# A change to a kernel

A Trainium2 kernel in Tile for eight cores. Each change is traced through the code before it is run; then its result is given, and at the end why.

## The inputs

From the reference program:

~~~python
D_MODEL = 1024
BATCH = 1
SEQ = 512
DEPTH = 1
CHUNK = 64
GDN_HEADS = 4
GDN_DK = 128
GDN_DV = 128
CONV_W = 4
GLA_HEADS = 4
GLA_DK = 64
GLA_DV = 128
GLA_RANK = 16
GLA_NORMALIZER = 16.0
HGRN_HEADS = 4
HGRN_EXPAND = 128
HGRN_DV = 128
LB_FLOOR = 1e-30
N_EXPERTS = 16
N_GROUPS = 4
EXPERTS_PER_GROUP = N_EXPERTS // N_GROUPS
TOP_K = 2
D_FF = 256
ALPHA = (2.0 * DEPTH) ** 0.25
BETA = (8.0 * DEPTH) ** -0.25
LN_EPS = 1e-5
RMS_EPS = 1e-6
GDN_QK = GDN_HEADS * GDN_DK
GDN_V = GDN_HEADS * GDN_DV
GLA_QK = GLA_HEADS * GLA_DK
GLA_V = GLA_HEADS * GLA_DV
HGRN_QK = HGRN_HEADS * HGRN_EXPAND
HGRN_V = HGRN_HEADS * HGRN_DV
SPLIT_SIZES = (GDN_QK, GDN_QK, GDN_V, GDN_HEADS, GDN_HEADS, GDN_V,
               GLA_QK, GLA_QK, GLA_V, GLA_RANK, GLA_V,
               HGRN_QK, HGRN_QK, HGRN_V, HGRN_V,
               D_MODEL, D_MODEL, D_MODEL)
SPLIT_POINTS = tuple(int(v) for v in np.cumsum(SPLIT_SIZES)[:-1])
IN_WIDTH = int(sum(SPLIT_SIZES))
~~~

The reference program's inputs, by name, type and shape, before any split over the cores:

~~~text
x: bfloat16 [1, 512, 1024]
ln0_g: bfloat16 [1024]
ln0_b: bfloat16 [1024]
w_in: bfloat16 [1, 1024, 8728]
gdn_conv: bfloat16 [1, 4, 1536]
gdn_a_log: bfloat16 [1, 4]
gdn_dt_bias: bfloat16 [1, 4]
gdn_norm: bfloat16 [1, 128]
gla_w2: bfloat16 [1, 16, 256]
gla_b2: bfloat16 [1, 256]
gla_norm: bfloat16 [1, 128]
hgrn_lb_logits: bfloat16 [1, 512]
hgrn_norm: bfloat16 [1, 128]
w_br_a: bfloat16 [1, 512, 1024]
w_br_b: bfloat16 [1, 512, 1024]
w_br_c: bfloat16 [1, 512, 1024]
w_out: bfloat16 [1, 1024, 1024]
ln1_g: bfloat16 [1, 1024]
ln1_b: bfloat16 [1, 1024]
w_router: bfloat16 [1024, 16]
router_bias: bfloat16 [16]
w_gate: bfloat16 [1, 16, 1024, 256]
w_up: bfloat16 [1, 16, 1024, 256]
w_down: bfloat16 [1, 16, 256, 1024]
ln2_g: bfloat16 [1, 1024]
ln2_b: bfloat16 [1, 1024]
~~~

## The kernel

This version passes the check below. Parts that the changes do not touch are left out, as marked.

~~~python
from contextlib import contextmanager
import numpy as np
import ml_dtypes
import concourse.bass as bass
from concourse import mybir
from concourse.libnrt import PhysicalAddress, get_dma_mask_from_physical, logical_to_physical_core_id
BF = mybir.dt.bfloat16
F32 = mybir.dt.float32
ACTF = mybir.ActivationFunctionType
OP = mybir.AluOpType
AX = mybir.AxisListType
ALL = ("core_a", "core_b", "hbm")
G8 = [list(range(8))]
ALPHA = 2.0 ** 0.25
LN_EPS = 1e-5
RMS_EPS = 1e-6
LB_FLOOR = 1e-30
DIAG_CLAMP = 38.0
A_Q, A_K, A_V, A_BETA, A_DT, A_G = 0, 512, 1024, 1536, 1540, 1544
B_Q, B_K, B_V, B_LR, B_G = 2056, 2312, 2568, 3080, 3096
C_Q, C_F, C_I, C_G, M_A = 3608, 4120, 4632, 5144, 5656
def input_shard_spec():
    return {"x": (None, ALL, None), "w_gate": (None, ALL, None, None),
            "w_up": (None, ALL, None, None), "w_down": (None, ALL, None, None)}
def _bf(a):
    return np.asarray(a, dtype=np.float32).astype(ml_dtypes.bfloat16)
def _masks():
    j = np.arange(128)[:, None]
    i = np.arange(128)[None, :]
    ident = (i == j)
    strict = (i > j)
    m8T = strict & (i // 8 == j // 8)
    m8 = (i < j) & (i // 8 == j // 8)
    offs = []
    for s in (16, 32, 64, 128):
        offs.append((i // s == j // s) & (j % s < s // 2) & (i % s >= s // 2))
    d16 = (i >= j) & (i // 16 == j // 16)
    selr = np.zeros((128, 4, 64))
    for t in range(4):
        for p in range(128):
            selr[p, t, 16 * t + p % 16] = 1
    cols = [strict, m8T, m8, *offs, d16]
    return np.concatenate([_bf(c) for c in cols] + [_bf(selr.reshape(128, 256))], axis=1)
def kernel(tc, ins, outs):
    nc = tc.nc
    sp = nc.sync
    pid = sp.partition_id()
    sel_arm = nc.partition_id()
    ctx = []
    def enter(c):
        ctx.append(c)
        return c.__enter__()
    P = enter(tc.sbuf_pool(name="sb", bufs=1))
    psum = {}
    pools = [P]
    def sb(shape, dt, name, tag=None):
        return pools[-1].tile(shape, dt, name=name, tag=tag or name)
    def pg(shape, name, dt=F32):
        return psum["g"].tile(shape, dt, name=name, tag="g")
    def pp(shape, name, dt=F32):
        return psum["p"].tile(shape, dt, name=name, tag="p")
    def pq(shape, name, dt=F32):
        return psum["q"].tile(shape, dt, name=name, tag="q")
    @contextmanager
    def scratch(name, g, p, q):
        with tc.sbuf_pool(name="sb" + name, bufs=1) as own, tc.psum_pool(name="pg" + name, bufs=g) as g_, \
                tc.psum_pool(name="pp" + name, bufs=p) as p_, tc.psum_pool(name="pq" + name, bufs=q) as q_:
            pools.append(own)
            psum.update(g=g_, p=p_, q=q_)
            yield
            pools.pop()
    V, S_, T, GP = nc.vector, nc.scalar, nc.tensor, nc.gpsimd
    NOSYNC = mybir.DependencyInfo(mybir.DependencyClass.NoSync, mybir.DependencyReason.DATA)
    SYNC = mybir.DependencyInfo(mybir.DependencyClass.Sync, mybir.DependencyReason.DATA)
    phases = [[] for _ in range(8)]
    heads = {}
    def restart():
        for n in range(8):
            phases[n] = []
        heads.clear()
    def act(out, in_, func, bias=0.0, scale=1.0, ph=1, **kw):
        r = S_.activation(out, in_, func, bias=bias, scale=scale, **kw)
        if ph in heads:
            tc.add_manual_dep(r.ins, heads[ph], NOSYNC, reason="act table order")
        elif ph:
            for n in phases[ph - 1]:
                tc.add_manual_dep(r.ins, n, NOSYNC, reason="act table order")
        phases[ph].append(r.ins.name)
        return r
    def table(name, ph):
        r = S_.preload_act_table_set(name)
        if ph:
            for n in phases[ph - 1]:
                tc.add_manual_dep(r.ins, n, NOSYNC, reason="act table order")
        phases[ph].append(r.ins.name)
        heads[ph] = r.ins.name
    NM = 8
    mk = nc.inline_tensor(_masks(), name="masks")
    id_d = nc.inline_tensor(_bf(np.eye(128)), name="identity")
    selE_d = nc.inline_tensor(_bf(np.repeat(np.eye(16)[:, :, None], 128, axis=2)), name="selE")
    pi = np.arange(128)
    comb = 0.5 * (pi[:, None] % 64 == pi[None, :] % 64)
    triu_d = nc.inline_tensor(np.concatenate([np.triu(np.ones((128, 128))), comb], axis=1).astype(np.float32), name="triu")
    resets = np.ones((128, 512), np.float32)
    resets[:, ::128] = 0
    rst_d = nc.inline_tensor(resets, name="rst")
    table("natural_log_exp_and_others", 0)
    xs = sb([64, 1024], BF, "xs")
    S_.dma_start(out=xs[:], in_=ins["x"][0])
    identb_t = sb([128, 128], BF, "identb")
    identb = identb_t[:]
    S_.dma_start(out=identb, in_=id_d[:])
    ln0g = sb([128, 8], BF, "ln0g")
    ln0b = sb([128, 8], BF, "ln0b")
    with nc.allow_non_contiguous_dma("small vectors"):
        S_.dma_start(out=ln0g[:], in_=ins["ln0_g"].rearrange("(k p) -> p k", p=128))
        S_.dma_start(out=ln0b[:], in_=ins["ln0_b"].rearrange("(k p) -> p k", p=128))
    w = ins["w_in"][0].rearrange("(k p) n -> p k n", p=128)
    W1 = sb([128, 8, 128], BF, "W1")
    off1 = A_K + pid * 128 + (pid // 4) * (C_F - A_K - 512)
    sp.dma_start(out=W1[:], in_=w[:, :, bass.ds(off1, 128)])
    masks = sb([128, NM * 128 + 256], BF, "masks")
    triu = sb([128, 256], F32, "triu")
    def M(n):
        return masks[:, n * 128:(n + 1) * 128]
    maskS, m8T, m8, off16, off32, off64, off128, d16 = [M(n) for n in range(NM)]
    selr = masks[:, NM * 128:].rearrange("p (t o) -> p t o", t=4)
    def bc4(m, n=4):
        return m.unsqueeze(1).to_broadcast([128, n, 128])
    snd = sb([128, 6, 512], BF, "snd")
    with tc.psum_pool(name="ppL", bufs=1) as pl:
        psum["p"] = pl
        wz = sb([128, 512], BF, "wz")
        V.memset(wz[:], 0.0)
        ps_wm = pl.tile([128, 512], F32, name="ps_wm", tag="w")
        for _ in range(11):
            T.matmul(ps_wm[:], wz[:, 0:128], wz[:], start=True, stop=True)
        ones_f = sb([128, 128], F32, "ones_f")
        V.memset(ones_f[:], 1.0)
        nhalf = sb([128, 64], F32, "nhalf")
        V.memset(nhalf[:], -0.5)
        epsc = sb([128, 1], F32, "epsc")
        V.memset(epsc[:], LN_EPS)
        epsa = sb([128, 1], F32, "epsa")
        V.memset(epsa[:], LN_EPS / ALPHA ** 2)
        epsr = sb([128, 1], F32, "epsr")
        V.memset(epsr[:], RMS_EPS)
        def bnstats(x_t, n, name):
            st = sb([64, 2, 6], F32, name + "st")
            for u in range(2):
                V.bn_stats(st[:, u, :], x_t[:, u * 512:(u + 1) * 512])
            mv = sb([64, 2], F32, name + "mv")
            V.bn_aggr(mv[:], st[:])
            return mv
        mv0 = bnstats(xs, 64, "ln0")
        rs0 = sb([64, 1], F32, "rs0")
        act(rs0[:], mv0[:, 1:2], ACTF.Ln, bias=epsc[0:64, :], ph=0)
        act(rs0[:], rs0[:], ACTF.Exp, scale=-0.5, ph=0)
        xn0 = sb([64, 1024], BF, "xn0")
        V.tensor_scalar(xn0[:], xs[:], mv0[:, 0:1], rs0[:], OP.subtract, OP.mult)
        g0f = sb([128, 8], F32, "g0f")
        b0f = sb([128, 8], F32, "b0f")
        GP.tensor_copy(g0f[:], ln0g[:])
        GP.tensor_copy(b0f[:], ln0b[:])
        identf = sb([128, 128], F32, "identf")
        V.tensor_copy(identf[:], identb)
        hTm = P.tile([128, 8, 64], BF, name="hTm", tag="hTm")
        pt0 = pp([128, 8, 64], "pt0", BF)
        for k in range(8):
            T.transpose(pt0[:, k, :], xn0[:, k * 128:(k + 1) * 128], identb[0:64, 0:64])
        for k in range(8):
            if k % 4 < 2:
                V.tensor_scalar(hTm[:, k, :], pt0[:, k, :], g0f[:, k:k + 1], b0f[:, k:k + 1], OP.mult, OP.add)
            else:
                hTm_w = act(hTm[:, k, :], pt0[:, k, :], ACTF.Identity, bias=b0f[:, k:k + 1], scale=g0f[:, k:k + 1], ph=0)
        def after_h(r):
            tc.add_manual_dep(r.ins, hTm_w.ins.name, SYNC, reason="exchange first")
            return r
    hT = sb([128, 8, 8, 64], BF, "hT")
    with tc.collective(replica_groups=G8, shared_outs=[hT[:]], sems=2) as cc:
        for i_ in range(2):
            half = hT[:, :, 4 * i_:4 * i_ + 4, :].rearrange("p r k t -> p r (k t)")
            inc = cc.remote_dma_broadcast_einops(half, hTm[:, 4 * i_:4 * i_ + 4, :].rearrange("p k t -> p (k t)"),
                                                 remote_sem=cc.sems[i_], repeat="R p f -> S p R f")
            cc.wait_inc(cc.sems[i_], inc, acquire=[half])
    wbr = sb([128, 3, 4, 1024], BF, "wbr")
    wo = sb([128, 8, 1024], BF, "wo")
    ln2r = sb([128, 2, 512], BF, "ln2r")
    ln1c = sb([128, 2, 8], BF, "ln1c")
    wr = sb([128, 8, 16], BF, "wr")
    rb = sb([64, 16], BF, "rb")
    selE = sb([16, 2, 128], BF, "selE")
    wg = sb([128, 2, 8, 256], BF, "wg")
    wu = sb([128, 2, 8, 256], BF, "wu")
    wd = sb([128, 4, 1024], BF, "wd")
    gn = sb([128, 3], BF, "gn")
    gnh = sb([128, 3], F32, "gnh")
    def load_gu(e):
        return [sp.dma_start(out=w_[:, e], in_=ins[nm][0, e].rearrange("(k p) f -> p k f", p=128)) for w_, nm in ((wg, "w_gate"), (wu, "w_up"))]
    def load2():
        with nc.allow_non_contiguous_dma("small"):
            for x_, nm in enumerate(("gdn_norm", "hgrn_norm", "gla_norm")):
                sp.dma_start(out=gn[:, x_:x_ + 1], in_=ins[nm][0].unsqueeze(1))
        for x_, nm in enumerate(("w_br_a", "w_br_c", "w_br_b")):
            sp.dma_start(out=wbr[:, x_], in_=ins[nm][0].rearrange("(h p) n -> p h n", p=128))
        wosrc = ins["w_out"][0].rearrange("(k p) n -> p k n", p=128)
        for k in range(0, 8, 2):
            sp.dma_start(out=wo[:, k:k + 2, :], in_=wosrc[:, k:k + 2, :])
        for i_, nm in enumerate(("ln2_g", "ln2_b")):
            for u in range(2):
                sp.dma_start(out=ln2r[64 * u:64 * u + 64, i_, :], in_=ins[nm][0, u * 512:(u + 1) * 512].unsqueeze(0).to_broadcast([64, 512]))
        with nc.allow_non_contiguous_dma("small"):
            sp.dma_start(out=ln1c[:, 0, :], in_=ins["ln1_g"][0].rearrange("(k p) -> p k", p=128))
            sp.dma_start(out=ln1c[:, 1, :], in_=ins["ln1_b"][0].rearrange("(k p) -> p k", p=128))
            sp.dma_start(out=wr[:], in_=ins["w_router"].rearrange("(k p) n -> p k n", p=128))
            sp.dma_start(out=rb[:], in_=ins["router_bias"][:].unsqueeze(0).to_broadcast([64, 16]))
            sp.dma_start(out=selE[:], in_=selE_d[:, bass.ds(2 * pid, 2), :])
        load_gu(0)
    def arm_gdn():
        h = pid % 4
        restart()
        W = sb([128, 8, 898], BF, "Wg")
        L_AQ, L_AV, L_AG, L_M, L_BD = 0, 128, 256, 384, 896
        cw = sb([128, 3, 4], BF, "cw")
        alog = sb([128, 2], BF, "alog")
        conv = ins["gdn_conv"][0].rearrange("k c -> c k")
        def ldw(loc, off, n):
            return sp.dma_start(out=W[:, :, loc:loc + n], in_=w[:, :, off])
        with nc.allow_non_contiguous_dma("column slices"):
            ldw(L_BD, bass.ds(A_BETA + h, 1), 1)
            ldw(L_BD + 1, bass.ds(A_DT + h, 1), 1)
            ldw(L_AQ, bass.ds(A_Q + h * 128, 128), 128)
            for x_, o_ in enumerate((512, 0, 1024)):
                sp.dma_start(out=cw[:, x_, :], in_=conv[bass.ds(o_ + h * 128, 128), :])
            sp.dma_start(out=alog[:, 0:1], in_=ins["gdn_a_log"][0, bass.ds(h, 1)].unsqueeze(0).to_broadcast([128, 1]))
            sp.dma_start(out=alog[:, 1:2], in_=ins["gdn_dt_bias"][0, bass.ds(h, 1)].unsqueeze(0).to_broadcast([128, 1]))
            after_h(sp.dma_start(out=triu[:], in_=triu_d[:]))
            after_h(sp.dma_start(out=masks[:], in_=mk[:]))
            after_h(ldw(L_AV, bass.ds(A_V + h * 128, 128), 128))
            after_h(ldw(L_AG, bass.ds(A_G + h * 128, 128), 128))
            after_h(ldw(L_M, bass.ds(M_A + h * 512, 512), 512))
        xs_ = [sb([128, 515], BF, n) for n in ("xk", "xq", "xv")]
        dw = sb([128, 3, 4, 128], BF, "dw")
        cwf = sb([128, 3, 4], F32, "cwf")
        kq2 = sb([128, 8, 128], BF, "kq2")
        v2 = sb([128, 4, 128], BF, "v2")
        for t_ in xs_:
            GP.memset(t_[:, 0:3], 0.0)
        def proj(ps, loc, ks_, wt_=W):
            for k in ks_:
                T.matmul(ps[:], wt_[:, k, loc:loc + 128], hT[:, :, k, :], start=k == 0, stop=k == 7)
        tg = sb([128, 512], F32, "tg")
        def filler():
            ps_gt = pq([128, 512], "ps_gt")
            for k in range(8):
                proj(ps_gt, L_AG, [k])
                if k == 7:
                    act(tg[:], ps_gt[:], ACTF.Tanh, scale=0.5)
                yield
            for j in range(4):
                ps_m = pq([128, 512], "ps_m%d" % j)
                for k in range(8):
                    proj(ps_m, L_M + 128 * j, [k])
                    if k == 7:
                        act(snd[:, 2 + j, :], ps_m[:], ACTF.Tanh, scale=0.5)
                    if j == 1 and k == 0:
                        V.scalar_tensor_tensor(snd[:, 1, :], tg[:], 1.0, ps_gt[:], OP.add, OP.mult)
                    yield
        fillers = filler()
        def fill(n):
            for _ in range(n):
                next(fillers, None)
        def dwk(u):
            for k in range(4):
                V.tensor_scalar(dw[:, u, k, :], identb, cwf[:, u, k:k + 1], None, OP.mult)
        def convm(u):
            ps_cv = pg([128, 4, 128], "ps_cv%d" % u)
            for c in range(4):
                for k in range(4):
                    T.matmul(ps_cv[:, c, :], xs_[u][:, c * 128 + k:c * 128 + k + 128], dw[:, u, k, :], start=k == 0, stop=k == 3)
            return ps_cv
        def silu2(u, ps_cv):
            th = sb([128, 4, 128], F32, "th%d" % u)
            act(th[:], ps_cv[:], ACTF.Tanh, scale=0.5)
            V.scalar_tensor_tensor(kq2[:, 4 * u:4 * u + 4, :] if u < 2 else v2[:], th[:], 1.0, ps_cv[:], OP.add, OP.mult)
        def bk(t_):
            return t_.unsqueeze(2).to_broadcast([128, 4, 128])
        with tc.manual_schedule(engines={mybir.EngineType.PE, mybir.EngineType.DVE, mybir.EngineType.Activation, mybir.EngineType.Pool}):
            ps_wg = pq([128, 512], "ps_wg")
            for _ in range(16):
                T.matmul(ps_wg[:], wz[:, 0:128], wz[:], start=True, stop=True)
            al = sb([128, 2], F32, "al")
            V.tensor_copy(al[:], alog[:])
            V.tensor_copy(cwf[:], cw[:])
            expA = sb([128, 1], F32, "expA")
            act(expA[:], al[:, 0:1], ACTF.Exp, ph=0)
            dwk(0)
            ps_bd = pp([128, 4, 2], "ps_bd")
            ps_k = pg([128, 512], "ps_k")
            def bdm(hk):
                for k in range(4 * hk, 4 * hk + 4):
                    for r in range(8):
                        T.matmul(ps_bd[64 * (r % 2):64 * (r % 2) + 64, r // 2, :], hT[:, r, k, :], W[:, k, L_BD:L_BD + 2],
                                 start=k == 0 and r < 2, stop=k == 7, skip_group_check=True)
            ps_q = pg([128, 512], "ps_q")
            proj(ps_k, 0, range(4), W1)
            bdm(0)
            bdm(1)
            proj(ps_k, 0, range(4, 8), W1)
            proj(ps_q, L_AQ, range(0, 3))
            bd = sb([128, 4, 2], F32, "bd")
            V.tensor_copy(bd[:], ps_bd[:])
            zt = sb([128, 4], F32, "zt")
            V.tensor_scalar(zt[:], bd[:, :, 1], al[:, 1:2], None, OP.add)
            za = sb([128, 4], F32, "za")
            act(za[:], zt[:], ACTF.Abs, ph=0)
            beta = sb([128, 4], F32, "beta")
            act(beta[:], bd[:, :, 0], ACTF.Exp, scale=-1.0, ph=0)
            act(za[:], za[:], ACTF.Exp, scale=-1.0, ph=0)
            act(za[:], za[:], ACTF.Ln, bias=1.0, ph=0)
            S_.copy(xs_[0][:, 3:515], ps_k[:])
            cv_k = convm(0)
            V.tensor_scalar(beta[:], beta[:], 1.0, None, OP.add)
            V.reciprocal(beta[:], beta[:])
            V.scalar_tensor_tensor(za[:], zt[:], 0.0, za[:], OP.max, OP.add)
            gdec = sb([128, 4], F32, "gdec")
            V.tensor_scalar(gdec[:], za[:], expA[:], -1.0, OP.mult, OP.mult)
            ps_c = pp([128, 8], "ps_c")
            T.matmul(ps_c[:, 0:4], triu[:, 0:128], gdec[:], start=True, stop=True)
            T.matmul(ps_c[:, 4:8], ones_f[:], gdec[:], start=True, stop=True)
            table("exp_and_others", 1)
            cum = sb([128, 8], F32, "cum")
            V.tensor_copy(cum[:], ps_c[:])
            dg = sb([128, 4, 128], F32, "dg")
            for c in range(4):
                V.tensor_scalar(dg[:, c, :], identf[:], cum[:, c:c + 1], None, OP.mult)
            ecum = sb([128, 4], F32, "ecum")
            elast = sb([128, 4], F32, "elast")
            ektl = sb([128, 4], F32, "ektl")
            V.tensor_tensor(ektl[:], cum[:, 4:8], cum[:, 0:4], OP.subtract)
            dwk(1)
            proj(ps_q, L_AQ, range(3, 8))
            act(ecum[:], cum[:, 0:4], ACTF.Exp)
            act(elast[:], cum[:, 4:8], ACTF.Exp)
            act(ektl[:], ektl[:], ACTF.Exp)
            silu2(0, cv_k)
            ps_row = pg([128, 512], "ps_row")
            T.matmul(ps_row[:], ones_f[:], dg[:].rearrange("p c i -> p (c i)"), start=True, stop=True)
            S_.copy(xs_[1][:, 3:515], ps_q[:])
            sq = sb([128, 8, 128], BF, "sq")
            ss = sb([128, 8], F32, "ss")
            V.tensor_tensor(sq[:, 0:4, :], kq2[:, 0:4, :], kq2[:, 0:4, :], OP.mult)
            V.reduce_sum(ss[:, 0:4], sq[:, 0:4, :], axis=AX.X)
            V.tensor_scalar(ss[:, 0:4], ss[:, 0:4], 4 * RMS_EPS, None, OP.add)
            GP.tensor_tensor(ss[:, 0:4], ss[:, 0:4], nhalf[:, 0:4], OP.pow)
            cv_q = convm(1)
            ps_v = pp([128, 512], "ps_v")
            proj(ps_v, L_AV, range(8))
            dd = dg
            for c in range(4):
                V.tensor_scalar(dd[:, c, :], ps_row[:, c * 128:(c + 1) * 128], cum[:, c:c + 1], 0.0, OP.subtract, OP.min)
            dec = sb([128, 4, 128], BF, "dec")
            act(dec[:], dd[:], ACTF.Exp)
            erow = sb([128, 512], BF, "erow")
            act(erow[:], ps_row[:], ACTF.Exp)
            sc = sb([128, 4, 4], F32, "sc")
            kn, qn, knb, kbe, ks, vb = [sb([128, 4, 128], BF, n)[:] for n in ("kn", "qn", "knb", "kbe", "ks", "vb")]
            for c in range(4):
                V.tensor_scalar(kn[:, c, :], kq2[:, c, :], ss[:, c:c + 1], None, OP.mult)
            V.scalar_tensor_tensor(sc[:, 1, :], ss[:, 0:4], -1.0, beta[:], OP.mult, OP.mult)
            for c in range(4):
                V.tensor_scalar(knb[:, c, :], kq2[:, c, :], sc[:, 1, c:c + 1], None, OP.mult)
            def transp4(src, pt):
                for c in range(4):
                    T.transpose(pt[:, c, :], src[:, c, :], identb)
                return pt
            th1 = sb([128, 4, 128], F32, "th1")
            act(th1[:], cv_q[:], ACTF.Tanh, scale=0.5)
            knT = sb([128, 4, 128], BF, "knT")
            knbT = sb([128, 4, 128], BF, "knbT")
            pt_kn = transp4(kn, pg([128, 4, 128], "pt_kn", BF))
            pt_knb = transp4(knb, pg([128, 4, 128], "pt_knb", BF))
            S_.copy(knT[:], pt_kn[:])
            dec8 = sb([128, 4, 128], BF, "dec8")
            V.tensor_tensor(dec[:], dec[:], bc4(maskS), OP.mult)
            V.tensor_copy(knbT[:], pt_knb[:])
            V.tensor_tensor(dec8[:], dec[:], bc4(m8T), OP.mult)
            fill(2)
            ps_A = pg([128, 4, 128], "ps_A")
            for c in range(4):
                T.matmul(ps_A[:, c, :], knT[:, c, :], knbT[:, c, :], start=True, stop=True)
            def hal(name, tag=None):
                return [sb([128, 2, 128], BF, name + str(u), (tag or name) + str(u))[:] for u in range(2)]
            def mmh(name, *terms):
                ps = pg([128, 2, 128], name)
                for c in range(2):
                    for i, (l, r) in enumerate(terms):
                        lt = l if l is identb else l[:, c, :]
                        rt = r if r is identb else r[:, c, :]
                        T.matmul(ps[:, c, :], lt, rt, start=i == 0, stop=i == len(terms) - 1)
                return ps
            idb2 = identb.unsqueeze(1).to_broadcast([128, 2, 128])
            Pm, PT, PTI, P2, P2T, IP4 = [hal(n) for n in ("Pm", "PT", "PTI", "P2", "P2T", "IP4")]
            X = [hal("X%d" % l, "X%d_" % (l % 2)) for l in range(4)]
            XT = [hal("XT%d" % l, "XT%d_" % (l % 2)) for l in range(5)]
            YT = hal("YT")
            Yl = [hal("Yl%d" % l, "Yl%d_" % (l % 2)) for l in range(4)]
            NT = sb([128, 4, 128], BF, "NT")
# ... lines 409 to 416 left out
            for u in range(2):
                pt_ = pg([128, 2, 128], "pt_P%d" % u, BF)
                for c in range(2):
                    T.transpose(pt_[:, c, :], PT[u][:, c, :], identb)
                S_.copy(Pm[u], pt_[:])
                GP.tensor_tensor(PTI[u], PT[u], idb2, OP.add)
            fill(1)
            noff, noff_t = [], []
            for l, m in enumerate((off16, off32, off64, off128)):
# ... lines 426 to 428 left out
                if l == 0:
                    GP.tensor_tensor(t_[:], NT[:], bc4(m), OP.mult)
            for u in range(2):
                p1 = mmh("ps_p2", (PT[u], Pm[u]))
# ... lines 433 to 439 left out
            for u in range(2):
                p2 = mmh("ps_p4", (P2T[u], P2[u]), (identb, identb))
                p1 = mmh("ps_yt", (P2[u], PT[u]), (identb, P2T[u]))
                S_.copy(IP4[u], p2[:])
                V.tensor_tensor(YT[u], p1[:], PTI[u], OP.add)
# ... lines 445 to 453 left out
            fill(2)
            GP.tensor_tensor(ss[:, 4:8], ss[:, 4:8], nhalf[:, 4:8], OP.pow)
            for l, m in enumerate((off32, off64, off128)):
                GP.tensor_tensor(noff_t[l + 1][:], NT[:], bc4(m), OP.mult)
            decI = sb([128, 4, 128], BF, "decI")
            atT = sb([128, 4, 128], BF, "atT")
            qnT = sb([128, 4, 128], BF, "qnT")
            qiT = sb([128, 4, 128], BF, "qiT")
            for l in range(4):
                if l == 2:
                    pt_qn = transp4(qn, pp([128, 4, 128], "pt_qn", BF))
                    ps_Q = pp([128, 4, 128], "ps_Q")
                for u in range(2):
                    py = mmh("ps_yl%d" % l, (noff[l][u], X[l][u]))
# ... lines 468 to 474 left out
                if l < 3:
                    for u in range(2):
                        p1 = mmh("ps_xn%d" % l, (XT[l][u], Yl[l][u]), (identb, X[l][u]))
                        S_.copy(X[l + 1][u], p1[:])
                for u in range(2):
                    p2 = mmh("ps_xtn%d" % l, (Yl[l][u], XT[l][u]))
                    V.tensor_tensor(XT[l + 1][u], p2[:], XT[l][u], OP.add)
                if l == 0:
                    V.tensor_scalar(ss[:, 4:8], ss[:, 4:8], 128.0 ** -0.5, None, OP.mult)
                    for c in range(4):
                        V.tensor_scalar(qn[:, c, :], kq2[:, 4 + c, :], ss[:, 4 + c:5 + c], None, OP.mult)
                    GP.tensor_tensor(decI[:], dec[:], bc4(identb), OP.add)
                    V.tensor_scalar(sc[:, 0, :], beta[:], 0.5, None, OP.mult)
                    V.scalar_tensor_tensor(sc[:, 2, :], sc[:, 1, :], -1.0, ecum[:], OP.mult, OP.mult)
                    V.tensor_tensor(sc[:, 3, :], ss[:, 0:4], ektl[:], OP.mult)
                    GP.tensor_tensor(kbe, kq2[:, 0:4, :], bk(sc[:, 2, :]), OP.mult)
                    GP.tensor_tensor(ks, kq2[:, 0:4, :], bk(sc[:, 3, :]), OP.mult)
                if l == 1:
                    V.scalar_tensor_tensor(v2[:], th2[:], 1.0, cv_v[:], OP.add, OP.mult)
# ... lines 494 to 507 left out
            MT = sb([128, 4, 128], BF, "MT")
            GT = sb([128, 4, 128], BF, "GT")
            Sg = sb([128, 4, 128], BF, "Sg")
            def w_(c):
                T.matmul(ps_w[:, c, :], XTf[c], kbe[:, c, :], start=True, stop=True)
            def u_(c):
                T.matmul(ps_u[:, c, :], XTf[c], vb[:, c, :], start=True, stop=True)
# ... lines 515 to 535 left out
            for c in (1, 2, 3):
                T.matmul(ps_G[:, c, :], wt[:, c, :], atT[:, c, :], start=True, stop=True)
            ps_oA = pp([128, 4, 128], "ps_oA")
            fill(1)
            def o_(c):
                T.matmul(ps_oA[:, c, :], ut[:, c, :], atT[:, c, :], start=True, stop=c == 0)
                if c:
                    T.matmul(ps_oA[:, c, :], Sg[:, c, :], GT[:, c, :], start=False, stop=True)
            def Sc_(c):
                ps_Sc = pg([128, 128], "ps_S%d" % c)
                T.matmul(ps_Sc[:], ks[:, c, :], ut[:, c, :], start=True, stop=False)
                T.matmul(ps_Sc[:], MT[:, c, :], Sg[:, c, :], start=False, stop=True)
                V.tensor_copy(Sg[:, c + 1, :], ps_Sc[:])
            Sc_(1)
            V.tensor_tensor(GT[:, 1:4, :], qiT[:, 1:4, :], ps_G[:, 1:4, :], OP.subtract)
            o_(0)
            fill(1)
            Sc_(2)
            fill(1)
            o_(1)
            o_(2)
            fill(1)
            o_(3)
            V.tensor_copy(snd[:, 0, :], ps_oA[:].rearrange("p c i -> p (c i)"))
            fill(40)
        load2()
    def arm_hg():
        h = pid % 4
        restart()
        W = sb([128, 8, 1168], BF, "Wh")
        L_CF, L_LR, L_BQ, L_BK, L_TOK, L_CQ, L_CG, L_BG, L_M = 0, 128, 144, 208, 272, 528, 656, 784, 912
# ... lines 567 to 572 left out
        def ldw(loc, off, n):
            return sp.dma_start(out=W[:, :, loc:loc + n], in_=w[:, :, off])
        with nc.allow_non_contiguous_dma("column slices"):
            ldw(L_LR, bass.ds(B_LR, 16), 16)
            sp.dma_start(out=lbl[:], in_=ins["hgrn_lb_logits"][0, bass.ds(h * 128, 128)].unsqueeze(1))
            sp.dma_start(out=w2[:], in_=ins["gla_w2"][0][:, bass.ds(h * 64, 64)])
            for u in range(2):
                sp.dma_start(out=b2[64 * u:64 * u + 64, :], in_=ins["gla_b2"][0, bass.ds(h * 64, 64)].unsqueeze(1))
            ldw(L_TOK, bass.ds(C_I + h * 128, 128), 128)
            after_h(ldw(L_CQ, bass.ds(C_Q + h * 128, 128), 128))
            after_h(ldw(L_BQ, bass.ds(B_Q + h * 64, 64), 64))
            after_h(ldw(L_BK, bass.ds(B_K + h * 64, 64), 64))
            after_h(sp.dma_start(out=masks[:], in_=mk[:]))
            after_h(ldw(L_TOK + 128, bass.ds(B_V + h * 128, 128), 128))
            after_h(ldw(L_CG, bass.ds(C_G + h * 128, 128), 128))
            after_h(ldw(L_BG, bass.ds(B_G + h * 128, 128), 128))
            after_h(ldw(L_M, bass.ds(M_A + 2048 + h * 256, 256), 256))
            after_h(sp.dma_start(out=triu[:], in_=triu_d[:]))
        GP.memset(rst[:], 1.0)
        GP.memset(rst[:].rearrange("p (c s) -> p c s", s=128)[:, :, 0:1], 0.0)
        GP.memset(zc[:], 0.0)
        GP.memset(zb[:], 0.0)
        def projT(ps, loc, m, wt_=W):
            for k in range(8):
                T.matmul(ps, wt_[:, k, loc:loc + m], hT[:, :, k, :], start=k == 0, stop=k == 7)
# ... lines 598 to 607 left out
        V.tensor_scalar(lbm[:, 3:4], lb[:, 0:1], -qsc, qsc, OP.mult, OP.add)
        ps_f = pp([128, 512], "ps_f")
        projT(ps_f[:], 0, 128, W1)
        Ef = sb([128, 512], F32, "early5")
# ... lines 612 to 614 left out
        sigf = sb([128, 512], F32, "early7")
        act(L1[:], Ef[:], ACTF.Ln, bias=1.0, ph=0)
        act(sigf[:], L1[:], ACTF.Exp, scale=-1.0, ph=0)
        lgf = sb([128, 512], F32, "lgf")
        act(lgf[:], sigf[:], ACTF.Ln, bias=lbm[:, 0:1], scale=lbm[:, 1:2], ph=0)
        ps_lr = pp([16, 512], "ps_lr")
        projT(ps_lr[:], L_LR, 16)
        lrT = sb([16, 512], BF, "lrT")
        S_.copy(lrT[:], ps_lr[:])
        b2f = sb([128, 1], F32, "b2f")
        V.tensor_copy(b2f[:], b2[:])
        ps_l = pp([128, 256], "ps_l")
        for u in range(2):
            T.matmul(ps_l[64 * u:64 * u + 64, :], w2[:], lrT[:, 256 * u:256 * u + 256], start=True, stop=True)
        b2f = sb([128, 1], F32, "b2f")
        V.tensor_copy(b2f[:], b2[:])
        zla = sb([128, 256], F32, "zla")
        act(zla[:], ps_l[:], ACTF.Abs, bias=b2f[:], ph=0)
        act(zla[:], zla[:], ACTF.Exp, scale=-1.0, ph=0)
        act(zla[:], zla[:], ACTF.Ln, bias=1.0, ph=0)
        zl = sb([128, 256], F32, "zl")
        V.tensor_scalar(zl[:], ps_l[:], b2f[:], 0.0, OP.add, OP.min)
# ... lines 637 to 639 left out
        def tok_proj(x_):
            ps_ti = pq([128, 512], "ps_ti%d" % x_)
            projT(ps_ti[:], L_TOK + 128 * x_, 128)
            vT = sb([128, 512], BF, "vT%d" % x_)
            S_.copy(vT[:], ps_ti[:])
            return vT
        def tok_tr(x_, vT):
            ps_t = pp([128, 4, 128], "ps_t%d" % x_, BF)
            for c in range(4):
                T.transpose(ps_t[:, c, :], vT[:, c * 128:(c + 1) * 128], identb)
            V.tensor_copy(vtok[:, x_], ps_t[:])
        vT0 = tok_proj(0)
        def diag_attn(nm, width, lg, lscale, qb, kb, vcol, stacked, z6, slot):
            n = width
            EN = V if stacked else GP
# ... lines 655 to 657 left out
            D = sb([128, n], F32, nm + "D16")
            c16 = cumt[:].rearrange("p (b s) -> p b s", s=16)
            EN.tensor_tensor(D[:].rearrange("p (b s) -> p b s", s=16), c16,
                            c16[:, :, 7:8].to_broadcast([128, n // 16, 16]), OP.subtract)
            V.tensor_scalar(D[:], D[:], DIAG_CLAMP / lscale, -DIAG_CLAMP / lscale, OP.min, OP.max)
            ep = sb([128, n], BF, nm + "ep")
# ... lines 664 to 669 left out
            for li, sz in enumerate((128, 64, 32)):
# ... lines 671 to 675 left out
                nb = n // sz
                mid = cb[:, :, hf - 1:hf].to_broadcast([128, nb, hf])
                EN.tensor_tensor(db[:, :, 0:hf], mid, cb[:, :, 0:hf], OP.subtract)
                EN.tensor_tensor(db[:, :, hf:sz], cb[:, :, hf:sz], mid, OP.subtract)
# ... lines 680 to 693 left out
            Dk = sb([128, n], F32, nm + "Dk")
            EN.tensor_tensor(Dk[:].rearrange("p (c s) -> p c s", s=128), cc_[:, :, 127:128].to_broadcast([128, nch, 128]), cc_, OP.subtract)
            ek = sb([128, n], BF, nm + "ek")
            act(ek[:], Dk[:], ACTF.Exp, scale=lscale)
# ... lines 698 to 700 left out
            def sl(t_, c, a=0, b=128):
                if stacked:
                    return t_[64 * (c // 2):64 * (c // 2) + 64, (c % 2) * 128 + a:(c % 2) * 128 + b]
                return t_[:, c * 128 + a:c * 128 + b]
# ... lines 705 to 707 left out
            for u, cs in enumerate(groups):
                ps_D = pp([128, ng, 128], nm + "psD%d" % u)
                ps_O = pp([128, ng, 128], nm + "psO%d" % u)
                for i, c in enumerate(cs):
                    T.matmul(ps_D[:, i, :], sl(en, c), sl(ep, c), start=True, stop=True)
# ... lines 713 to 723 left out
            dk = 64 if stacked else 128
            pt_k = pp([128, 4, dk], nm + "ptk", BF)
            kst = sb([128, 4, dk], BF, nm + "kst")
            if stacked:
                for u in range(2):
                    T.transpose(pt_k[:, 2 * u:2 * u + 2, :].rearrange("p a b -> p (a b)"), ek[:, u * 128:(u + 1) * 128], identb)
                S_.copy(kst[:].rearrange("p (hh cc) d -> p cc hh d", hh=2), pt_k[:].rearrange("p (cc hh) d -> p cc hh d", cc=2))
            else:
                for c in range(4):
                    T.transpose(pt_k[:, c, :], ek[:, c * 128:(c + 1) * 128], identb)
                S_.copy(kst[:], pt_k[:])
            vv = vtok[:, vcol]
            ps_U = pp([128, 3, 128], nm + "psU")
            Sf = sb([128, 4, 128], F32, nm + "Sf")
            Sb = sb([128, 4, 128], BF, nm + "Sb")
            def part(c):
                return slice(64 * (c // 2), 64 * (c // 2) + 64) if stacked else slice(0, 128)
# ... lines 741 to 750 left out
            for u, cs in enumerate(groups):
                ps_o = pp([128, ng, 128], nm + "pso%d" % u)
                for i, c in enumerate(cs):
                    T.matmul(ps_o[:, i, :], vv[:, c, :], At[:, c, :], start=True, stop=c == 0)
# ... lines 755 to 763 left out
        kcb = sb([128, 512], BF, "kcb")
        GP.tensor_scalar(kcb[:], sigf[:], lbm[:, 2:3], lbm[:, 3:4], OP.mult, OP.add)
        tok_tr(0, vT0)
        diag_attn("c", 512, lgf, 1.0, cqb, kcb, 0, False, zc, 0)
# ... lines 768 to 809 left out
    table("natural_log_exp_and_others", 2)
    GP.tensor_scalar(gnh[:], gn[:], 0.25 / ALPHA, None, OP.mult)
    ones_b = sb([128, 128], BF, "ones_b")
    GP.memset(ones_b[:], 1.0)
    l1f = sb([128, 2, 8], F32, "l1f")
    GP.tensor_copy(l1f[:], ln1c[:])
    yb = sb([128, 8, 64], BF, "yb")
    with tc.manual_schedule(engines={mybir.EngineType.PE, mybir.EngineType.DVE, mybir.EngineType.Activation}):
# ... lines 818 to 821 left out
        def warm(n):
            ps_w1 = pq([128, 512], "ps_w1")
            for _ in range(n):
                T.matmul(ps_w1[:], identb, hTm[:].rearrange("p k t -> p (k t)"), start=True, stop=True)
        warm(6)
        grp = [(slice(0, 4), slice(0, 4), 0), (slice(4, 8), slice(4, 8), 0), (slice(8, 12), slice(4, 8), 2)]
        ps_s = []
        for x_, (o, r, sl) in enumerate(grp):
            sq_w = V.tensor_tensor(sq[:, o, :], rcv[:, r, sl, :], rcv[:, r, sl, :], OP.mult)
            if x_ == 0:
                late = load_gu(1) + [sp.dma_start(out=wd[:, 2 * e:2 * e + 2, :], in_=ins["w_down"][0, e].rearrange("(f p) n -> p f n", p=128))
                                     for e in range(2)]
                for r_ in late:
                    tc.add_manual_dep(r_.ins, sq_w.ins.name, SYNC, reason="exchange first")
            ps_s.append((pp if x_ < 2 else pq)([128, 4, 64], "ps_s%d" % x_))
            T.matmul(ps_s[x_][:], ones_b[:], sq[:, o, :], start=True, stop=True)
        warm(4)
        def ln_(x_):
            act(lr_[:, grp[x_][0], :], ps_s[x_][:], ACTF.Ln, bias=epsr[:], scale=1.0 / 128.0, ph=2)
        def ex_(x_):
            act(rr[:, grp[x_][0], :], lr_[:, grp[x_][0], :], ACTF.Exp, scale=-0.5, ph=2)
        for x_ in range(3):
            ln_(x_)
            ex_(x_)
        def zg(x_):
            o, r, sl = grp[x_]
            V.scalar_tensor_tensor(z[:, o, :], rcv[:, r, sl, :], gnh[:, x_:x_ + 1], rcv[:, r, sl + 1, :], OP.mult, OP.mult)
        def zr(x_):
            o = grp[x_][0]
            V.tensor_tensor(z[:, o, :], z[:, o, :], rr[:, o, :], OP.mult)
# ... lines 852 to 858 left out
        for x_ in range(3):
            yx = sb([128, 8, 64], F32, "yx%d" % x_) if x_ < 2 else yb
            tmp = yx if x_ == 0 else sb([128, 8, 64], F32, "ytmp%d" % x_)
            for u in range(2):
# ... lines 863 to 872 left out
                if x_:
                    (GP if x_ == 1 else V).tensor_tensor(yx[:, q, :], tmp[:, q, :], acc[:, q, :], OP.add)
            acc = yx
        ps_x1 = pp([128, 512], "ps_x1")
        for u in range(2):
            for kk in range(4):
                T.matmul(ps_x1[64 * u:64 * u + 64, kk * 128:(kk + 1) * 128], hTm[:, 4 * u + kk, :], identb, start=kk == 0, stop=False, skip_group_check=True)
        for k in range(8):
            for u in range(2):
                T.matmul(ps_x1[64 * u:64 * u + 64, :], yb[:, k, :], wo[:, k, u * 512:(u + 1) * 512], start=False, stop=k == 7, skip_group_check=True)
        def ln_stats(ps_x, name, ph, warm_=None):
# ... lines 884 to 887 left out
            V.scalar_tensor_tensor(mv[:, 1:2], mv[:, 0:1], mv[:, 0:1], mv[:, 1:2], OP.mult, OP.add)
            ps_m = pp([128, 2], name + "psm")
            T.matmul(ps_m[:], triu[:, 128:256], mv[:], start=True, stop=True)
            if warm_ is not None:
# ... lines 892 to 894 left out
            V.tensor_copy(mo[:, 0:1], ps_m[:, 0:1])
            act(mo[:, 2:3], mo[:, 2:3], ACTF.Ln, bias=epsa[:], scale=-1.0, ph=ph)
            act(mo[:, 2:3], mo[:, 2:3], ACTF.Exp, scale=-0.5, ph=ph)
            return mo
# ... lines 899 to 902 left out
        V.tensor_scalar(xn1[:], ps_x1[:], mo1[:, 0:1], mo1[:, 2:3], OP.subtract, OP.mult)
        pt1 = pp([128, 4, 128], "pt1", BF)
        for kk in range(4):
            T.transpose(pt1[:, kk, :], xn1[:, kk * 128:(kk + 1) * 128], identb)
        warm(3)
        h1m = sb([128, 2, 8, 32], BF, "h1m")
# ... lines 909 to 912 left out
        for i_, (hf, ks_) in enumerate(pieces):
            n_ = ks_.stop - ks_.start
            a_ = sb([128, n_, 32], F32, "aff1%d" % i_)
            av = a_[:].rearrange("p (u kk) t -> p u kk t", kk=4)
            V.tensor_tensor(av, pt1v[:, hf, ks_.start // 4:ks_.stop // 4], l1f[:, 0, ks_].rearrange("p (u kk) -> p u kk", kk=4).unsqueeze(3).to_broadcast([128, n_ // 4, 4, 32]), OP.mult)
            V.tensor_tensor(h1m[:, hf, ks_], a_[:], l1f[:, 1, ks_].unsqueeze(2).to_broadcast([128, n_, 32]), OP.add)
        cb = sb([128, 2, 8, 64], BF, "cb")
        hm = sb([128, 4, 4, 8, 16], BF, "hm")
# ... lines 921 to 926 left out
            def half(ps, w_, ks_):
                for k in ks_:
                    T.matmul(ps[:], w_[:, e, k, f * 128:(f + 1) * 128], h1T[:, hf, :, k, :], start=k == 0, stop=k == 7)
# ... lines 930 to 939 left out
        def gu_act(hf, j, p1, p2):
            e = j // 2
            tt = sb([128, 8, 32], F32, "mt%d" % (j % 2))
            act(tt[:], p1[:], ACTF.Tanh, scale=0.5, ph=3)
            sg = sb([128, 8, 32], BF, "ms%d" % (j % 2))
            V.scalar_tensor_tensor(sg[:], tt[:], 1.0, p1[:], OP.add, OP.mult)
            hr = sb([128, 8, 32], BF, "mh%d" % (j % 2))
            V.tensor_tensor(hr[:], sg[:], p2[:], OP.mult)
            def scale():
                V.tensor_tensor(hm[:, j, 2 * hf:2 * hf + 2].rearrange("p t r q -> p r t q"), hr[:].rearrange("p r (t q) -> p r t q", t=2),
                                cb[:, e, :, 32 * hf:32 * hf + 32].rearrange("p r (t q) -> p r t q", t=2), OP.mult)
            return scale
        def combine_cast():
            for e in range(2):
                ps_cb = pp([128, 512], "ps_cb%d" % e)
                T.matmul(ps_cb[:], selE[:, e, :], cAll[:].rearrange("p r t -> p (r t)"), start=True, stop=True)
                S_.copy(cb[:, e].rearrange("p r t -> p (r t)"), ps_cb[:])
        def down(t):
            for u in range(2):
                ps_y = pp([128, 512], "ps_y%d%d" % (t, u))
                for j in range(4):
                    T.matmul(ps_y[:], hm[:, j, t].rearrange("p r q -> p (r q)"), wd[:, j, u * 512:(u + 1) * 512], start=j == 0, stop=j == 3)
                (S_.copy if u == 0 else V.tensor_copy)(sY[t][:, u * 512:(u + 1) * 512], ps_y[:])
        ps_x2 = pq([128, 512], "ps_x2")
        def sum_res():
            for u in range(2):
                for kk in range(4):
                    for hf in range(2):
                        T.matmul(ps_x2[64 * u + 32 * hf:64 * u + 32 * hf + 32, kk * 128:(kk + 1) * 128], h1m[:, hf, 4 * u + kk, :], identb,
                                 start=kk == 0, stop=False, skip_group_check=True)
        def sum_in(t):
            for u in range(2):
                T.matmul(ps_x2[64 * u:64 * u + 64, :], selr[:, t, :], rY[t][:, u * 512:(u + 1) * 512], start=False, stop=t == 3, skip_group_check=True)
        with tc.collective(replica_groups=G8, shared_outs=[h1T, cAll[:]], sems=4) as cc:
            for i_, (hf, ks_) in enumerate(pieces):
                inc = cc.remote_dma_broadcast_einops(h1T[:, hf, :, ks_].rearrange("p r k t -> p r (k t)"), h1m[:, hf, ks_].rearrange("p k t -> p (k t)"),
                                                     remote_sem=cc.sems[i_], repeat="R p f -> S p R f")
                cc.wait_inc(cc.sems[i_], inc, acquire=[h1T[:, hf, :, ks_]])
            ps_r = pp([64, 16], "ps_r")
            for hf in range(2):
                for k in range(8):
# ... lines 981 to 999 left out
            emask = sb([64, 4, 4], F32, "emask")
            V.tensor_tensor(emask[:], sel[:], t4[:, 1, :].unsqueeze(2).to_broadcast([64, 4, 4]), OP.is_ge)
            V.tensor_tensor(emask[:], emask[:], t4[:, 4, :].unsqueeze(2).to_broadcast([64, 4, 4]), OP.mult)
            cmb = sb([64, 16], F32, "cmb")
            V.tensor_tensor(cmb[:], emask[:].rearrange("p a b -> p (a b)"), scs[:], OP.mult)
# ... lines 1005 to 1010 left out
            warm(3)
            pt_c = pp([16, 64], "pt_c", BF)
            pend = [gu_mm(0, 0)]
            pend.append(gu_mm(0, 1, lambda: T.transpose(pt_c[:], cmbb[:], identb[0:64, 0:64])))
            cmT = sb([16, 64], BF, "cmT")
            V.tensor_copy(cmT[:], pt_c[:])
# ... lines 1017 to 1027 left out
        with tc.collective(replica_groups=G8, shared_outs=[wbr[:, 1]], sems=6) as cc:
            def piece(t):
                down(t)
                inc = cc.remote_dma_broadcast_einops(rY[t], sY[t], remote_sem=cc.sems[t], rearrange="R (S p) c -> S (R p) c")
                cc.wait_inc(cc.sems[t], inc, acquire=[rY[t]])
# ... lines 1033 to 1043 left out
            for u, c_ in enumerate((slice(0, 512), slice(512, 768), slice(768, 1024))):
                n_ = c_.stop - c_.start
                ps_y = (pp if u < 2 else pg)([128, n_], "ps_y3%d" % u)
                for j in range(4):
                    T.matmul(ps_y[:], hm[:, j, 3].rearrange("p r q -> p (r q)"), wd[:, j, c_], start=j == 0, stop=j == 3)
# ... lines 1049 to 1059 left out
        with tc.collective(replica_groups=G8, shared_outs=[fv], sems=2) as cc:
# ... lines 1061 to 1063 left out
            for arm in tc.SwitchCoreId([mybir.EngineType.Pool]):
# ... lines 1065 to 1072 left out
                if rank == 0:
                    cc.wait_entry_barrier(synchronizes=[])
                    for q in range(2):
                        cc.wait_inc(cc.sems[q], sum(m.bit_count() for m in masks_[1:]), acquire=[fv[:, q]])
        sp.dma_start(out=outs[0][0][0:64, :].rearrange("t (u c) -> u t c", u=2), in_=fin[:].rearrange("p q n -> p (q n)"))
        for q in range(2):
            for u in range(2):
                (sp if u == 0 else S_).dma_start(out=outs[0][0].rearrange("(r t) (u q n) -> u q t r n", r=8, u=2, q=2)[u, q, :, 1:8], in_=fv[64 * u:64 * u + 64, q, 1:8])
    for c in reversed(ctx):
        c.__exit__(None, None, None)
~~~

## The check

Each version is built for the chip and then run in the instruction-level simulator with its race detector on. The run must end, and the outputs must be finite and agree with the reference within bounds. A version can fail by a data race, a semaphore race, a deadlock, NaN or inf, wrong values, a read of memory that it has not written, or a refusal by the build. The simulator fills memory that was never written with NaN and refuses most reads of bytes that still belong to an earlier tile. Tile gives a tile its slot at its first write; tiles of one tag take their slots in the order in which the code first writes them, while other ready work may be reordered; a deadlock over slots is found when the kernel is built. The race detector takes semaphore waits and drains, with what follows from them, as order. Queue order serves between TensorE's matmuls and transposes, except in the row-tile case below; on another engine it does not order a compute instruction's write after an earlier compute instruction's read, whatever the distance. It also counts as data races, when nothing orders them, two engines on one PSUM bank and 32-partition quadrant, reads included; two matmuls from different row tiles of one tiling mode into one bank and quadrant; and two Pool instructions in which different Q7 cores both read or both write the same 16 partitions, the cores being counted from each operand's start partition. A wait on an engine's compute instruction covers its earlier compute instructions. Most reads of SBUF or PSUM bytes last written under another tensor's name are refused, padding included.

## Change 1, to the kernel above

~~~diff
--- before.py
+++ after.py
@@ -165,14 +165,15 @@
         identf = sb([128, 128], F32, "identf")
         V.tensor_copy(identf[:], identb)
         hTm = P.tile([128, 8, 64], BF, name="hTm", tag="hTm")
-        pt0 = pp([128, 8, 64], "pt0", BF)
+        pt0_ = [pl.tile([128, 4, 64], BF, name="pt0%d" % e, tag="t%d" % e) for e in range(2)]
+        pt0 = [pt0_[(k % 4) // 2][:, 2 * (k // 4) + k % 2, :] for k in range(8)]
         for k in range(8):
-            T.transpose(pt0[:, k, :], xn0[:, k * 128:(k + 1) * 128], identb[0:64, 0:64])
+            T.transpose(pt0[k], xn0[:, k * 128:(k + 1) * 128], identb[0:64, 0:64])
         for k in range(8):
             if k % 4 < 2:
-                V.tensor_scalar(hTm[:, k, :], pt0[:, k, :], g0f[:, k:k + 1], b0f[:, k:k + 1], OP.mult, OP.add)
+                V.tensor_scalar(hTm[:, k, :], pt0[k], g0f[:, k:k + 1], b0f[:, k:k + 1], OP.mult, OP.add)
             else:
-                hTm_w = act(hTm[:, k, :], pt0[:, k, :], ACTF.Identity, bias=b0f[:, k:k + 1], scale=g0f[:, k:k + 1], ph=0)
+                hTm_w = act(hTm[:, k, :], pt0[k], ACTF.Identity, bias=b0f[:, k:k + 1], scale=g0f[:, k:k + 1], ph=0)
         def after_h(r):
             tc.add_manual_dep(r.ins, hTm_w.ins.name, SYNC, reason="exchange first")
             return r
@@ -231,9 +232,9 @@
             ldw(L_BD + 1, bass.ds(A_DT + h, 1), 1)
             ldw(L_AQ, bass.ds(A_Q + h * 128, 128), 128)
             for x_, o_ in enumerate((512, 0, 1024)):
-                sp.dma_start(out=cw[:, x_, :], in_=conv[bass.ds(o_ + h * 128, 128), :])
-            sp.dma_start(out=alog[:, 0:1], in_=ins["gdn_a_log"][0, bass.ds(h, 1)].unsqueeze(0).to_broadcast([128, 1]))
-            sp.dma_start(out=alog[:, 1:2], in_=ins["gdn_dt_bias"][0, bass.ds(h, 1)].unsqueeze(0).to_broadcast([128, 1]))
+                GP.dma_start(out=cw[:, x_, :], in_=conv[bass.ds(o_ + h * 128, 128), :])
+            GP.dma_start(out=alog[:, 0:1], in_=ins["gdn_a_log"][0, bass.ds(h, 1)].unsqueeze(0).to_broadcast([128, 1]))
+            GP.dma_start(out=alog[:, 1:2], in_=ins["gdn_dt_bias"][0, bass.ds(h, 1)].unsqueeze(0).to_broadcast([128, 1]))
             after_h(sp.dma_start(out=triu[:], in_=triu_d[:]))
             after_h(sp.dma_start(out=masks[:], in_=mk[:]))
             after_h(ldw(L_AV, bass.ds(A_V + h * 128, 128), 128))
~~~

### Trace

1. Inventory.
   - Hunk 1a replaces the single PSUM tile `pt0` (`[128, 8, 64]` BF, tag `p`, pool `ppL`) with two `[128, 4, 64]` BF tiles, tags `t0` and `t1`, same pool. `pt0` becomes a list of eight slices.
   - Hunk 1b changes the eight transposes, the four `V.tensor_scalar` reads and the four `act` reads to use `pt0[k]`. `hTm_w` is still the last `act`.
   - Hunk 2 moves five loads in `arm_gdn` from `sp.dma_start` to `GP.dma_start`: three into `cw[:, x_, :]` and two into `alog`. Their sources are indexed by `bass.ds(... h ...)`.

2. Is the index map of hunk 1 a bijection? The tile is `(k % 4) // 2` and the slot is `2 * (k // 4) + k % 2`. k=0 gives tile 0 slot 0, and k=1 gives tile 0 slot 1. k=2 gives tile 1 slot 0, and k=3 gives tile 1 slot 1. k=4 and k=5 give tile 0 slots 2 and 3. k=6 and k=7 give tile 1 slots 2 and 3. Each of the eight slots is used once, and the reader loop uses the same `pt0[k]`, so each slice is written by its own transpose before its read.

3. Does the reader split agree with the tile split? `if k % 4 < 2` sends k=0, 1, 4, 5 to the Vector engine, and those are tile 0. The rest go to `act`, and those are tile 1. Each tile is therefore read by one engine only.

4. PSUM space and slots. The tags of `ppL` were `w` and `p`; they are now `w`, `t0` and `t1`. Each tile is 4 * 64 * 2 = 512 bytes per partition, padded to one 2 KiB bank, with `bufs=1`. That is three banks of eight. No other printed `pp` call falls inside the `ppL` block: `bnstats` takes only `sb` tiles. Each tag has one tile, so no slot is waited for.

5. Are the operands of the transposes legal? The output is `[128, 64]` BF at byte offset 128 * slot, the input is `xn0[:, k*128:(k+1)*128]` of `[64, 128]`, and the identity is `[64, 64]`. The Trainium skill, on the PSUM page, says that a transpose of 2-byte elements writes pairs as 4-byte words and that unit step, even runs and a 4-byte start put each element at its own address. 64 elements at multiples of 128 bytes meet that. Vector and Scalar reads of BF from PSUM are allowed.

6. Can the split open a bank race? Before, the Vector and Scalar reads shared one bank and had to be ordered against each other. Now the Tensor engine may write tile 1 while the Vector engine reads tile 0. These are two live tiles, and each PSUM tile has a bank of its own. Within one tile, reads follow writes through tracked dependencies, and tile-wide bank tracking orders the transpose of k=4 against the read of k=0 in tile 0.

7. What lost ordering could matter downstream? Vector and Scalar writes to `hTm` can now overlap in time, but they fill distinct 128-byte slices. The first collective reads `hTm[:, 0:4, :]` and `hTm[:, 4:8, :]`, each written by both engines, and both dependencies come from tracked accesses. `after_h` waits only on `hTm_w`, and its DMAs write `triu`, `masks` and `W`, none of which the Vector writes to `hTm` touch. The manual edge expresses bandwidth order rather than memory safety, so its weaker meaning changes no value.

8. Hunk 2, the destinations. `cw` is `[128, 3, 4]` BF and is read by `V.tensor_copy(cwf[:], cw[:])`; `alog` is read by `V.tensor_copy(al[:], alog[:])`. Both are tracked tiles, so the readers wait for the completion of the Pool-issued loads. No load casts. The source of `cw` has 2-byte runs, 128 * 4 = 512 per load, and the block sits inside `allow_non_contiguous_dma`. The Trainium skill lists simple loads as legal on the software path too, so the transfer itself is allowed from Pool.

9. Hunk 2, the addresses. The source offset is `o_ + h * 128`, with `h = pid % 4` and `pid = sp.partition_id()`, where `sp = nc.sync`. Which engine holds this value? It is obtained on the Sync engine. The Trainium skill's overview states that each engine has its own instruction stream, sequencer and program counter, so a runtime value fetched by the Sync sequencer is not at hand on Pool's sequencer.

10. Does any printed line give Pool the value? The other printed uses of `pid` and of `h` are `off1` with `sp.dma_start(out=W1[:], ...)`, `ldw` through `sp.dma_start`, `selE` in `load2` through `sp`, and in `arm_hg` the loads of `lbl`, `w2` and `b2`, again through `sp`. The DMAs that the Scalar queue issues (`xs`, `identb`, `ln0g`, `ln0b`) have static addresses. The all-engine form also exists beside it, as `sel_arm = nc.partition_id()`, a separate value. If the Sync value served every engine, that second call would be redundant. So in the printed lines the Sync value meets only Sync instructions.

11. Follow the first moved load, `x_` = 0: `conv[bass.ds(512 + h * 128, 128), :]` issued on Pool. Its address expression, 512 plus 128 times `pid % 4`, must be formed from a Pool register, but `pid` names a Sync one. No copy, broadcast or Pool-side `partition_id()` stands between them. The instruction has an operand that its engine cannot read, and the same holds for `alog` through `bass.ds(h, 1)`. A builder that tracks per-engine values has to reject this when the instruction is emitted. If it did not, Pool's register would hold some other value and a wrong head's convolution weights would be loaded, giving finite but wrong values. The left-out lines that call the arms are not guessed at; they cannot rebind `pid` inside `arm_gdn` unless they assign it, and no printed line does.

12. Neighbours on Pool. The five loads come just before `GP.memset(t_[:, 0:3], 0.0)`, which touches other bytes. Descriptor generation on Pool only costs time.

13. Weighing. Hunk 1 is sound: the map is a bijection, each bank has one reader engine, and three banks are in use. Hunk 2 has sound destinations and dependencies, but its dynamic offsets come from a value fetched on the Sync engine. That fault would be met while the kernel is built, before any simulation, so a refusal ranks first. The remaining doubt is whether the builder re-forms the partition id for Pool by itself, which no printed line shows. The forecast is a refusal by the build, with a pass as the alternative.

Verdict before the run: the build refuses it (chance of passing: 33 in 100).

### Result

The version was refused by the build.

~~~text
AssertionError: Invalid engine Pool for AP AP(tensor=DRamTensorHandle(name='gdn_conv', shape=VecI64([1, 4, 1536]), dtype=dt.bfloat16, base_partition=0, manual_sbuf_range=None, manual_base_name=None, donated_from=None), offset=RuntimeValue(val=BinaryOp(left=RuntimeValue(val=BinaryOp(left=RuntimeValue(val=BinaryOp(left=RuntimeValue(val=RegisterHandle(name="SP_tmp_partition_id_94", engine=SP), min_val=0, max_val=7, guaranteed_mod_val=0, out_of_modulus=1), right=RuntimeValue(val=4, min_val=4, max_val=4, guaranteed_mod_val=0, out_of_modulus=4), op=python_mod), min_val=0, max_val=3, guaranteed_mod_val=0, out_of_modulus=1), right=RuntimeValue(val=128, min_val=128, max_val=128, guaranteed_mod_val=0, out_of_modulus=128), op=mult), min_val=0, max_val=384, guaranteed_mod_val=0, out_of_modulus=128), right=RuntimeValue(val=512, min_val=512, max_val=512, guaranteed_mod_val=0, out_of_modulus=512), op=a
~~~

## Trying a fix

Steps 9 to 11 found it: the message names Pool, `gdn_conv`, `SP_tmp_partition_id_94` with engine=SP, and offset 512, so `x_` = 0; it is cut at `op=a`. Both `alog` loads share the slip. Pool needs its own partition id, from which all five addresses are formed.

~~~diff
--- before.py
+++ after.py
@@ -46,4 +46,5 @@
     sp = nc.sync
     pid = sp.partition_id()
+    pid_pool = nc.gpsimd.partition_id()
     sel_arm = nc.partition_id()
     ctx = []
@@ -220,4 +221,5 @@
     def arm_gdn():
         h = pid % 4
+        h_pool = pid_pool % 4
         restart()
         W = sb([128, 8, 898], BF, "Wg")
@@ -233,7 +235,7 @@
             ldw(L_AQ, bass.ds(A_Q + h * 128, 128), 128)
             for x_, o_ in enumerate((512, 0, 1024)):
-                GP.dma_start(out=cw[:, x_, :], in_=conv[bass.ds(o_ + h * 128, 128), :])
-            GP.dma_start(out=alog[:, 0:1], in_=ins["gdn_a_log"][0, bass.ds(h, 1)].unsqueeze(0).to_broadcast([128, 1]))
-            GP.dma_start(out=alog[:, 1:2], in_=ins["gdn_dt_bias"][0, bass.ds(h, 1)].unsqueeze(0).to_broadcast([128, 1]))
+                GP.dma_start(out=cw[:, x_, :], in_=conv[bass.ds(o_ + h_pool * 128, 128), :])
+            GP.dma_start(out=alog[:, 0:1], in_=ins["gdn_a_log"][0, bass.ds(h_pool, 1)].unsqueeze(0).to_broadcast([128, 1]))
+            GP.dma_start(out=alog[:, 1:2], in_=ins["gdn_dt_bias"][0, bass.ds(h_pool, 1)].unsqueeze(0).to_broadcast([128, 1]))
             after_h(sp.dma_start(out=triu[:], in_=triu_d[:]))
             after_h(sp.dma_start(out=masks[:], in_=mk[:]))
~~~

`pid_pool` is fetched on Pool, so all five offsets are formed from a register of the issuing engine and name the same head as before. The `ldw` loads keep `h` on Sync. The new risks are one more Pool register, a builder that lacks this form on Pool, and a second fault that the refusal hid, in the 512 two-byte runs of each `cw` load or in the split of `pt0`. None looks likely, so a pass is expected. Chance of passing: 84 in 100.

The patched version passed the check.

The run confirms that the build takes all five Pool loads once their offsets come from `pid_pool`, and that the patched version, not run on a chip, passes with the split of `pt0` in it. No run tested the `alog` loads alone. The patch cures the fault for the check, gives up no part of the change and adds no order; no other printed Pool DMA takes its offset from `pid`.

## Why change 1 failed

A DMA's run-time offset has to live in a register of the engine that issues the DMA. The message rejects Pool for an address built on a register of SP, and the ground is that each engine has its own instruction stream and sequencer. Before the change, every printed DMA whose address uses `pid` or `h` was issued through `sp`, the engine that fetched `pid`, and that protected these lines.

On a chip. The build refuses this version, so no program exists and nothing reaches a chip.

The trace in hindsight. The forecast was right, and steps 9 to 11 decided it. The doubt in step 13, whether the builder re-forms the partition id for Pool by itself, is settled: it does not. Step 10's inference from the separate `sel_arm = nc.partition_id()` was a guess. The runs agree with it as far as the Sync value goes, but they did not try `sel_arm` in a DMA address. The patched version keeps both hunks and passes, so the split of `pt0` passes in it, and so do the transfers that step 8 found legal from Pool. Recounted: three banks, eight distinct slots. Step 10's list of Scalar-queue DMAs leaves out the final output stores issued through `S_`, whose addresses are static too.

To carry over. When a DMA with a run-time offset is moved to another issuing engine, trace the offset back to the engine whose register holds it, here `sp.partition_id()`, and check that the new issuing engine is that one; if it is not, form the offset from a value that the new engine holds, such as one fetched on it.
